# A change to a kernel

A Trainium2 kernel in Tile for eight cores. Each change is traced through the code before it is run; then its result is given, and at the end why.

## The inputs

From the reference program:

~~~python
D_MODEL = 2048
BATCH = 1
SEQ = 256
DEPTH = 1
N_META = 16
POOL_WINDOWS = (2, 4, 8, 16)
POOL_GROUP = 256
POOL_WIDTH = POOL_GROUP * len(POOL_WINDOWS)
MLA_HEADS = 16
Q_LORA = 512
KV_LORA = 512
QK_NOPE = 128
QK_ROPE = 64
V_DIM = 128
QK_DIM = QK_NOPE + QK_ROPE
MLA_WIDTH = MLA_HEADS * V_DIM
ROPE_THETA = 10000.0
SOFTMAX_SCALE = QK_DIM ** -0.5
D_FF = 5632
Q_BLOCK = 128
EPS = 1e-6
SPLITS = (POOL_WIDTH,
          POOL_WIDTH + Q_LORA,
          POOL_WIDTH + Q_LORA + KV_LORA,
          POOL_WIDTH + Q_LORA + KV_LORA + QK_ROPE,
          POOL_WIDTH + Q_LORA + KV_LORA + QK_ROPE + D_MODEL)
IN_COLS = POOL_WIDTH + Q_LORA + KV_LORA + QK_ROPE + 2 * D_MODEL
kernel_name = 'hybrid_pool_mla_macaron_block'
_drawn_inputs = setup_float32
def setup_float32(seed: int = 0) -> dict:
    key = jax.random.key(0)
    ks = jax.random.split(key, 32)
    def dense(k, shape, fan_in):
        return jax.random.normal(k, shape, jnp.float32) * (fan_in ** -0.5)
    def gain(k, shape):
        return 1.0 + 0.1 * jax.random.normal(k, shape, jnp.float32)
    return {
        'x': jax.random.normal(ks[0], (BATCH, SEQ, D_MODEL), jnp.float32),
        'meta_tokens': jax.random.normal(ks[1], (N_META, D_MODEL), jnp.float32),
        'norm_ffn1_pre': gain(ks[2], (DEPTH, D_MODEL)),
        'norm_ffn1_post': gain(ks[3], (DEPTH, D_MODEL)),
        'ffn1_w_gu': dense(ks[4], (DEPTH, D_MODEL, 2 * D_FF), D_MODEL),
        'ffn1_w_down': dense(ks[5], (DEPTH, D_FF, D_MODEL), D_FF),
        'norm_mix_pre': gain(ks[6], (DEPTH, D_MODEL)),
        'norm_mix_post': gain(ks[7], (DEPTH, D_MODEL)),
        'w_in': dense(ks[8], (DEPTH, D_MODEL, IN_COLS), D_MODEL),
        'pool_w': dense(ks[9], (DEPTH, len(POOL_WINDOWS), POOL_GROUP, POOL_GROUP), POOL_GROUP),
        'pool_scale': gain(ks[10], (DEPTH, POOL_WIDTH)),
        'w_pool_o': dense(ks[11], (DEPTH, POOL_WIDTH, D_MODEL), POOL_WIDTH),
        'q_a_norm': gain(ks[12], (DEPTH, Q_LORA)),
        'w_q_b': dense(ks[13], (DEPTH, Q_LORA, MLA_HEADS * QK_DIM), Q_LORA),
        'kv_a_norm': gain(ks[14], (DEPTH, KV_LORA)),
        'w_kv_b': dense(ks[15], (DEPTH, KV_LORA, MLA_HEADS * (QK_NOPE + V_DIM)), KV_LORA),
        'w_mla_o': dense(ks[16], (DEPTH, MLA_WIDTH, D_MODEL), MLA_WIDTH),
        'w_out': dense(ks[17], (DEPTH, D_MODEL, D_MODEL), D_MODEL),
        'norm_ffn2_pre': gain(ks[18], (DEPTH, D_MODEL)),
        'norm_ffn2_post': gain(ks[19], (DEPTH, D_MODEL)),
        'ffn2_w_gu': dense(ks[20], (DEPTH, D_MODEL, 2 * D_FF), D_MODEL),
        'ffn2_w_down': dense(ks[21], (DEPTH, D_FF, D_MODEL), D_FF),
    }
def setup_float32(seed=0):
    import zlib
    import numpy as np
    out = dict(_drawn_inputs(seed))
    spreads = {}
    factors = {'q_a_norm': 4.507, 'kv_a_norm': 3.482, 'pool_scale': 3.089}
    for name, (base, spread) in spreads.items():
        noise = np.random.default_rng([zlib.crc32(name.encode()), seed]).standard_normal(out[name].shape)
        drawn = base * np.exp(spread * noise) if base else spread * noise
        out[name] = __import__('jax').numpy.asarray(drawn.astype(out[name].dtype))
    for name, factor in factors.items():
        out[name] = (out[name] * factor).astype(out[name].dtype)
    return out
def setup_inputs():
    return {k: jnp.asarray(v).astype(jnp.bfloat16) for k, v in setup_float32(0).items()}
~~~

## The kernel

This version passes the check below.

~~~python
import numpy as np
import ml_dtypes
from concourse import mybir
import concourse.bass as bass
BF = mybir.dt.bfloat16
F32 = mybir.dt.float32
ALU = mybir.AluOpType
ACT = mybir.ActivationFunctionType
C8 = ("core_a", "core_b", "hbm")
G = [list(range(8))]
D = 2048
L = 272
HALF = [(0, 144), (144, 128)]
REAL = [(16, 128), (144, 128)]
EPS = 1e-6
SCALE = 192.0 ** -0.5
def input_shard_spec():
    last = (None, None, C8)
    return {
        "ffn1_w_down": last,
        "ffn2_w_down": last,
        "w_pool_o": last,
        "w_q_b": last,
        "w_kv_b": last,
        "w_mla_o": last,
        "w_out": last,
        "norm_ffn1_post": (None, C8),
        "norm_mix_pre": (None, C8),
        "norm_mix_post": (None, C8),
        "norm_ffn2_pre": (None, C8),
        "norm_ffn2_post": (None, C8),
        "q_a_norm": (None, C8),
        "kv_a_norm": (None, C8),
    }
def _consts():
    ident = np.eye(128, dtype=np.float32)
    k = np.arange(128)
    mask = np.where(k[None, :] <= k[:, None], 0.0, -1e30).astype(np.float32)
    maskT = mask
    pos = np.arange(L, dtype=np.float32)
    inv = (10000.0 ** (-np.arange(0, 64, 2, dtype=np.float32) / 64)).astype(np.float32)
    ang = (pos[:, None] * inv[None, :]).astype(np.float32)
    ang = np.concatenate([ang, ang], axis=1)
    cos, sin = np.cos(ang).T, np.sin(ang).T
    sgn = np.where(np.arange(64) < 32, -1.0, 1.0)[:, None]
    sinm = sin * sgn
    cc = np.concatenate([cos, cos], 0)
    ss = np.concatenate([sinm, sinm], 0)
    selkv = np.zeros((128, 128), np.float32)
    selkv[1:16:2, :] = 1.0 / 512
    sel2 = np.zeros((128, 2), np.float32)
    sel2[0:16:2, 0] = 1.0 / 512
    sel2[1:16:2, 1] = 1.0 / 512
    selc = np.concatenate([selkv[0:16], sel2[0:16]], axis=1).astype(np.float32)
    tabs = np.concatenate([cc, ss], axis=1).astype(ml_dtypes.bfloat16)
    bfc = np.concatenate([ident.astype(ml_dtypes.bfloat16), maskT.astype(ml_dtypes.bfloat16)], axis=1)
    pt = np.zeros((8, 4 + L), np.float32)
    for c in range(8):
        w = (2, 4, 8, 16)[c // 2]
        for j in range(4):
            pt[c, j] = 1.0 if w >= (2 << j) else 0.0
        pt[c, 4:] = 1.0 / np.minimum(np.arange(1, L + 1), w)
    pt = np.repeat(pt[:, None, :], 128, axis=1)
    return bfc, tabs, selc, np.ascontiguousarray(pt.astype(np.float32))
def kernel(tc, ins, outs):
    from contextlib import ExitStack
    nc = tc.nc
    out = outs[0]
    bfc_np, tab_np, sel_np, pt_np = _consts()
    bfc_d = nc.inline_tensor(bfc_np, name="bfc")
    tab_d = nc.inline_tensor(tab_np, name="tabs")
    sel_d = nc.inline_tensor(sel_np, name="selc")
    pt_d = nc.inline_tensor(pt_np, name="ptab")
    psp = nc.sync.partition_id()
    E = mybir.EngineType
    with ExitStack() as es:
        wp = es.enter_context(tc.sbuf_pool(name="w", bufs=1))
        dp = es.enter_context(tc.sbuf_pool(name="dest", bufs=1))
        sp = es.enter_context(tc.sbuf_pool(name="sb", bufs=1))
        tp = es.enter_context(tc.sbuf_pool(name="tmp", bufs=2))
        pp = es.enter_context(tc.psum_pool(name="ps", bufs=1))
        V, A, Sq, P = nc.vector, nc.scalar, nc.sync, nc.gpsimd
        mm = nc.tensor.matmul
        uid = [0]
        def acc(shape, dt=F32):
            uid[0] += 1
            return pp.tile(shape, dt, name=f"acc{uid[0]}", tag="acc", bufs=6)
        def aux(shape, dt=F32):
            uid[0] += 1
            return pp.tile(shape, dt, name=f"aux{uid[0]}", tag="aux", bufs=2)
        def tmp(shape, dt=F32):
            uid[0] += 1
            if len(shape) == 2 and shape[1] <= 2:
                return tp.tile(shape, dt, name=f"t{uid[0]}", tag="tiny", bufs=12)
            k = "tf" if dt == F32 else "tb"
            return tp.tile(shape, dt, name=f"t{uid[0]}", tag=k, bufs=5 if dt == F32 else 6)
        def src(shape, name):
            return sp.tile(shape, BF, name=name, tag="src", bufs=5)
        def sbt(shape, dt, name):
            return sp.tile(shape, dt, name=name)
        def run(passes, side=()):
            side = list(side)
            for i, f in enumerate(passes):
                while side and side[0][0] <= i:
                    side.pop(0)[1]()
                f()
            for _, f in side:
                f()
        def ps_pass(*a, **k):
            return lambda: mm(*a, **k)
        chain = []
        flight = [100.0]
        def load(dst, srcap):
            i = Sq.dma_start(out=dst, in_=srcap)
            ins_ = getattr(i, "ins", i)
            n = 1
            for d in dst.shape:
                n *= d
            cost = n * 2 / 330e3 * (2.0 if dst.shape[-1] < 256 else 1.0)
            left = flight[0] - cost
            for prev, c in reversed(chain):
                left -= c
                if left < 0:
                    tc.add_manual_dep(ins_, prev.name, mybir.DependencyInfo(mybir.DependencyClass.Sync, mybir.DependencyReason.DATA), reason="bounded queue")
                    break
            chain.append((ins_, cost))
        es.enter_context(tc.manual_schedule(engines={E.PE, E.Activation}))
        x, meta = ins["x"], ins["meta_tokens"]
        xt = [wp.tile([128 if i else 16, D], BF, name=f"x{i}", tag=f"wd{i}") for i in range(3)]
        bfc = sbt([128, 256], BF, "bfcs")
        tabs = sbt([128, 2 * L], BF, "tabss")
        selc = sbt([16, 130], F32, "selcs")
        gv1 = sbt([16, 128], BF, "gv1")
        gv = sbt([17, 128], BF, "gv")
        xsa = sbt([128, 3, 256], BF, "xsa")
        xs = [xsa[0:16, 0, :], xsa[:, 1, :], xsa[:, 2, :]]
        ptab = sbt([128, 4 + L], F32, "ptabs")
        g2b = sbt([128, 256], BF, "g2b")
        A.dma_start(out=bfc[:], in_=bfc_d[:, :])
        Sq.dma_start(out=xt[1][:], in_=x[0, 0:128, :])
        Sq.dma_start(out=gv1[:], in_=ins["norm_ffn1_pre"][0, :].rearrange("(a b) -> a b", a=16))
        Sq.dma_start(out=xt[2][:], in_=x[0, 128:256, :])
        A.dma_start(out=xt[0][:], in_=meta[:, :])
        A.preload_act_table_set("natural_log_exp_and_others")
        def load_consts():
            row = 0
            for nm in ("norm_ffn1_post", "norm_mix_pre", "norm_mix_post", "norm_ffn2_pre"):
                P.dma_start(out=gv[row : row + 2, :], in_=ins[nm][0, :].rearrange("(a b) -> a b", a=2))
                row += 2
            P.dma_start(out=gv[8:16, :], in_=ins["pool_scale"][0, :].rearrange("(a b) -> a b", a=8))
            P.dma_start(out=gv[16:17, 0:64], in_=ins["q_a_norm"][:, :])
            P.dma_start(out=gv[16:17, 64:128], in_=ins["kv_a_norm"][:, :])
            P.dma_start(out=selc[:], in_=sel_d[:, :])
            load(xs[0], meta[:, bass.ds(psp * 256, 256)])
            load(xs[1], x[0, 0:128, bass.ds(psp * 256, 256)])
            load(xs[2], x[0, 128:256, bass.ds(psp * 256, 256)])
            load(tabs[:], tab_d[:, :])
            load(ptab[:], pt_d[bass.ds(psp, 1), :, :].rearrange("a p n -> (a p) n"))
            load(g2b[:], ins["norm_ffn2_post"][0:1, :].broadcast_to([128, 256]))
        ident = bfc[:, 0:128]
        mask = bfc[:, 128:256]
        selkv = selc[:, 0:128]
        sel2 = selc[:, 128:130]
        cosT = tabs[:, 0 * L : 1 * L]
        sinT = tabs[:, 1 * L : 2 * L]
        onesf = sbt([128, 128], F32, "onesf")
        V.memset(onesf[:], 1.0)
        onesd = sbt([8, 128], F32, "onesd")
        V.memset(onesd[:], 1.0 / D)
        eps = sbt([128, 1], F32, "eps")
        V.memset(eps[:], EPS)
        ones_b = sbt([128, 1], BF, "ones_b")
        V.memset(ones_b[:], 1.0)
        blk_b = sbt([128, 2], BF, "blk_b")
        V.memset(blk_b[:], 0.0)
        V.memset(blk_b[0:64, 0:1], 1.0)
        V.memset(blk_b[64:128, 1:2], 1.0)
        u_sb = sbt([128, 16 + L], F32, "u_sb")
        V.memset(u_sb[:, 0:16], 0.0)
        ssx = sbt([128, 3], F32, "ssx")
        V.memset(ssx[:], 1.0)
        identf = sbt([128, 128], F32, "identf")
        V.tensor_copy(identf[:], ident)
        def load_gu(w, i, by_columns):
            wr = w[0, :, :].rearrange("(k p) n -> p k n", p=128)
            t = wp.tile([128, 16, 1408], BF, name=f"wgu{i}", tag="wgu")
            def g(ks, a, b):
                load(t[:, ks, a:b], wr[:, ks, bass.ds(psp * 704 + a, b - a)])
            def u(ks, a, b):
                load(t[:, ks, 768 + a : 768 + b], wr[:, ks, bass.ds(psp * 704 + 5632 + a, b - a)])
            def rest(ks):
                load(t[:, ks, 704:768], wr[:, ks, bass.ds(psp * 704 + 5632 + 640, 64)])
            if by_columns:
                for k in range(4):
                    ks = slice(4 * k, 4 * k + 4)
                    g(ks, 0, 256)
                    u(ks, 0, 256)
            for k2 in range(8):
                ks = slice(2 * k2, 2 * k2 + 2)
                a = 256 if by_columns else 0
                g(ks, a, 704)
                u(ks, a, 640)
                rest(ks)
            return t
        MS = (0, 1, 2, 5, 3, 4)
        def load_down(w, i):
            wr = w[0, :, :].rearrange("(c k) n -> k c n", c=8)
            wc = w[0, :, :].rearrange("(c k) n -> c k n", c=8)
            tiles = [None] * 6
            for t in MS:
                wt = wp.tile([128, 8 if t < 5 else 4, 256], BF, name=f"wd{i}_{t}", tag=f"wd{t}")
                if t < 5:
                    for ch in range(2):
                        cs = slice(ch * 4, ch * 4 + 4)
                        load(wt[:, cs, :], wr[t * 128 : t * 128 + 128, cs, :])
                else:
                    load(wt[:].rearrange("p j n -> p (j n)"), wc[:, 640:704, :].rearrange("c (k j) n -> c k (j n)", j=4))
                tiles[t] = wt
            return tiles
        def load_sq(w, name, nk, slot):
            r = w[0, :, :].rearrange("(k p) n -> p k n", p=128)
            ts = []
            for k in range(0, nk, 8):
                t = wp.tile([128, 8, 256], BF, name=f"{name}{k}", tag=f"wd{slot + k // 8}")
                for k4 in range(2):
                    load(t[:, k4 * 4 : k4 * 4 + 4, :], r[:, k + k4 * 4 : k + k4 * 4 + 4, :])
                ts.append(t)
            return lambda k, cols: ts[k // 8][:, k % 8, cols]
        def down_passes(ps_of, w, hid, feature_major):
            n = 44
            i = 0
            for t in MS:
                for c in range(8 if t < 5 else 4):
                    yield t, c, dict(start=i == 0, stop=i == n - 1)
                    i += 1
        xg = wp.tile([128, 16, L], BF, name="xg", tag="wqkv")
        wgu1 = load_gu(ins["ffn1_w_gu"], 1, False)
        load_consts()
        shared = []
        def dest(shape, dt, name):
            t = dp.tile(shape, dt, name=name)
            shared.append(t)
            return t
        hid_d = [dest([128, 8 if m < 5 else 4, L], BF, f"hid_d{m}") for m in range(6)]
        st_d = [[dest([8, n], F32, f"st_d{j}_{h}") for h, (s, n) in enumerate(HALF)] for j in range(2)]
        hg_d = [dest([128, 8, 2 * n], BF, f"hg_d{h}") for h, (s, n) in enumerate(HALF)]
        cq_d = [dest([128, 4, n], BF, f"cq_d{h}") for h, (s, n) in enumerate(HALF)]
        ck_d = [dest([128, 4, n], BF, f"ck_d{h}") for h, (s, n) in enumerate(HALF)]
        cs_d = [dest([16, n], F32, f"cs_d{h}") for h, (s, n) in enumerate(HALF)]
        d_d = [dest([128, 8, 128], BF, f"d_d{h}") for h in range(2)]
        of_d = [dest([128, 8, 256], BF, f"of_d{h}") for h in range(2)]
        o_d = [t[:, :, 0:256] for t in of_d]
        fs_d = [dest([128, 8, 1], F32, f"fs_d{h}") for h in range(2)]
        y_d = [t[:, :, 0:256] for t in hg_d]
        cc = es.enter_context(tc.collective(replica_groups=G, shared_outs=[t[:] for t in shared], sems=48))
        sem_i = [0]
        def bcast(dst, s_ap, pat="R p f -> S p R f", sizes=None):
            s = cc.sems[sem_i[0]]
            sem_i[0] += 1
            inc = cc.remote_dma_broadcast_einops(dst, s_ap, remote_sem=s, repeat=pat, sizes=sizes)
            cc.wait_inc(s, inc, acquire=[dst])
        PACK = "R (p j) f -> S (R p) j f"
        ROW = "R p f -> S (R p) f"
        tb = [(0, 0, 16), (1, 16, 128), (2, 144, 128)]
        gpre = sbt([128, 16], F32, "gpre")
        def xpose(i, s, kh):
            ps = acc([128, 8, 128], BF)
            for k in range(8):
                kt = kh * 8 + k
                nc.tensor.transpose(ps[:, k, :], xt[i][:, kt * 128 : kt * 128 + 128], ident)
            if (i, kh) == (1, 0):
                gps = aux([128, 16], BF)
                nc.tensor.transpose(gps[:], gv1[:], ident[0:16, 0:16])
                V.tensor_copy(gpre[:], gps[:])
            dst = xg[:, kh * 8 : kh * 8 + 8, s : s + 128]
            if (i, kh) == (1, 1):
                for k in range(8):
                    A.mul(dst[:, k, :], ps[:, k, :], gpre[:, 8 + k : 9 + k])
            else:
                V.tensor_tensor(dst, ps[:], gpre[:, kh * 8 : kh * 8 + 8].unsqueeze(2).broadcast_to([128, 8, 128]), ALU.mult)
        xpose(1, 16, 0)
        xpose(1, 16, 1)
        xpose(2, 144, 0)
        ps = aux([128, 16, 16], BF)
        for kt in range(16):
            nc.tensor.transpose(ps[:, kt, :], xt[0][:, kt * 128 : kt * 128 + 128], ident[0:16, 0:16])
        V.tensor_tensor(xg[:, :, 0:16], ps[:], gpre[:].unsqueeze(2).broadcast_to([128, 16, 16]), ALU.mult)
        xpose(2, 144, 1)
        r1 = sbt([128, L], F32, "r1")
        def x_stats():
            for i, s, n in tb:
                j = wp.tile([128, D], BF, name=f"junk{i}", tag="wd3")
                A.activation(j[0:n, :], xt[i][:], ACT.Square, accum_out=ssx[0:n, i : i + 1])
            lnx = sbt([128, 3], F32, "lnx")
            A.activation(lnx[:], ssx[:], ACT.Ln, scale=1.0 / D, bias=eps[:])
            rx = sbt([128, 3], F32, "rx")
            A.activation(rx[:], lnx[:], ACT.Exp, scale=-0.5)
            A.preload_act_table_set("silu_and_others")
            return rx
        def x_rstd(rx):
            r1p = aux([128, L])
            for i, s, n in tb:
                dg = tmp([128, 128])
                V.tensor_scalar(dg[0:n, 0:n], identf[0:n, 0:n], rx[0:n, i : i + 1], None, ALU.mult)
                mm(r1p[:, s : s + n], lhsT=onesf[0:n, :], rhs=dg[0:n, 0:n], start=True, stop=True)
            V.tensor_copy(r1[:], r1p[:])
        xT = sbt([128, 2, L], BF, "xT")
        gcol = sbt([128, 17], F32, "gcol")
        gpost = sbt([128, 2], F32, "gpost")
        g2h = sbt([128, 256], F32, "g2h")
        def load_xT():
            for mf in range(2):
                ps = aux([128, L], BF)
                for i, s, n in tb:
                    nc.tensor.transpose(ps[:, s : s + n], xs[i][:, mf * 128 : mf * 128 + 128], ident[0:n, 0:n])
                V.tensor_copy(xT[:, mf, :], ps[:])
            gps = aux([128, 17], BF)
            nc.tensor.transpose(gps[:], gv[:], ident[0:17, 0:17])
            V.tensor_copy(gcol[:], gps[:])
            V.tensor_scalar(gpost[:], gcol[:, 0:2], 0.5, None, ALU.mult)
            V.tensor_scalar(g2h[:], g2b[:], 0.5, None, ALU.mult)
        def gcols(m):
            return slice(m * 128, m * 128 + 128)
        def ucols(m):
            return slice(768 + m * 128, 768 + m * 128 + 128)
        LEFT = slice(640, 768)
        rx = x_stats()
        def up1(ms, side):
            pss = {m: [acc([128, L]), acc([128, L])] if m < 5 else [aux([128, L])] for m in ms}
            def passes():
                for kt in range(16):
                    f = dict(start=kt == 0, stop=kt == 15)
                    for m in ms:
                        for q, cols in enumerate((gcols(m), ucols(m)) if m < 5 else (LEFT,)):
                            yield ps_pass(pss[m][q][:], lhsT=wgu1[:, kt, cols], rhs=xg[:, kt, :], **f)
            run(passes(), side)
            for m in ms:
                p = 128 if m < 5 else 64
                gp, up = (pss[m][0][:], pss[m][1][:]) if m < 5 else (pss[m][0][0:64, :], pss[m][0][64:128, :])
                a = tmp([128, L])
                V.tensor_tensor(a[0:p, :], gp, r1[0:p], ALU.mult)
                b = tmp([128, L], BF)
                V.tensor_tensor(b[0:p, :], up, r1[128 - p : 128], ALU.mult)
                t = tmp([128, L], BF)
                A.activation(t[0:p, :], a[0:p, :], ACT.Silu)
                hd = sp.tile([p, L], BF, name=f"hida_{m}", tag="hid", bufs=6)
                V.tensor_tensor(hd[:], t[0:p, :], b[0:p, :], ALU.mult)
                if m < 5:
                    bcast(hid_d[m][:], hd[:])
                else:
                    bcast(hid_d[m][:], hd[:], PACK, dict(j=4))
        up1([0, 1, 2, 5], [(70, lambda: x_rstd(rx))])
        flight[0] = 4.0
        wd1 = load_down(ins["ffn1_w_down"], 1)
        flight[0] = 3.2
        wina = wp.tile([128, 16, 320], BF, name="wina")
        wing = wp.tile([128, 16, 512], BF, name="wing")
        wr = ins["w_in"][0, :, :].rearrange("(k p) n -> p k n", p=128)
        for c0, n, o in ((1024, 64, 0), (1536, 64, 64), (None, 64, 128), (0, 128, 192)):
            for kh in range(2):
                ks = slice(8 * kh, 8 * kh + 8)
                load(wina[:, ks, o : o + n], wr[:, ks, 2048:2112] if c0 is None else wr[:, ks, bass.ds(psp * n + c0, n)])
        wqr = wp.tile([128, 4, 2, 64], BF, name="wqr")
        up1([3], ())
        up1([4], [(10, load_xT)])
        A.preload_act_table_set("natural_log_exp_and_others")
        wqkv = wp.tile([128, 4, 896], BF, name="wqkv", tag="wqkv")
        wq_c = ins["w_q_b"][0, :, :].rearrange("(q j) n -> q j n", j=4)
        load(wqkv[:, :, 0:384], wq_c)
        for e in range(2):
            load(wqr[:, :, e, :], wq_c[:, :, e * 192 + 128 : e * 192 + 192])
        load(wqkv[:, :, 384:896], ins["w_kv_b"][0, :, :].rearrange("(q j) n -> q j n", j=4))
        for q, c in enumerate((2112, 4160)):
            for k4 in range(4):
                ks = slice(4 * k4, 4 * k4 + 4)
                load(wing[:, ks, q * 256 : q * 256 + 256], wr[:, ks, bass.ds(psp * 256 + c, 256)])
        def rstd_from(st, n, name):
            ps = aux([128, n])
            mm(ps[:], lhsT=onesd[:], rhs=st, start=True, stop=True)
            ln = tmp([128, 144])
            A.activation(ln[:, 0:n], ps[:], ACT.Ln, bias=eps[:])
            r = sp.tile([128, n], F32, name=name, tag=name if "rstd" in name else "rs", bufs=1 if "rstd" in name else 2)
            A.activation(r[:], ln[:, 0:n], ACT.Exp, scale=-0.5)
            return r
        def send_stats(v, n, st, name):
            ps = aux([1, n])
            sq = tmp([128, 2, n], BF)
            if isinstance(v, list):
                for i in range(2):
                    A.activation(sq[:, i, :], v[i], ACT.Square)
            else:
                A.activation(sq[:], v, ACT.Square)
            for i in range(2):
                mm(ps[:], lhsT=ones_b[:], rhs=sq[:, i, :], start=i == 0, stop=i == 1)
            s1 = sp.tile([1, n], F32, name=name, tag="row", bufs=3)
            A.copy(s1[:], ps[:])
            bcast(st, s1[:], ROW)
        h1 = [sbt([128, 2, n], F32, f"h1_{h}") for h, (s, n) in enumerate(HALF)]
        h2 = [sbt([128, 2, 128], F32, f"h2_{h}") for h in range(2)]
        rstd2 = [None, None]
        rstd3 = [None, None]
        def norm_add(ys, h, n, res, gp_cols, g_cols, hnew, dst, tag):
            st0, st1 = st_d[0][h][:, 0:n], st_d[1][h][:, 0:n]
            def one():
                send_stats(ys if isinstance(ys, list) else ys[:], n, st0, f"s1{tag}")
            def two():
                r = rstd_from(st0, n, f"r{tag}")
                hg = src([128, 2, n], f"hg{tag}")
                for mf in range(2):
                    t = tmp([128, 144])
                    V.scalar_tensor_tensor(t[:, 0:n], ys[mf] if isinstance(ys, list) else ys[:, mf, :], gp_cols[:, mf : mf + 1], r[:], ALU.mult, ALU.mult)
                    V.tensor_tensor(hnew[:, mf, :], t[:, 0:n], res[:, mf, :], ALU.add)
                    A.mul(hg[:, mf, :], hnew[:, mf, :], g_cols[:, mf : mf + 1])
                bcast(dst, hg[:].rearrange("p m n -> p (m n)"))
            def three():
                send_stats(hnew[:], n, st1, f"s2{tag}")
            return one, two, three
        def down1(side):
            seq = list(down_passes(None, None, None, True))
            ps = [[acc([128, n]) for _ in range(2)] for s, n in HALF]
            def passes():
                for part in (seq[:36], seq[36:]):
                    for h, (s, n) in enumerate(HALF):
                        for mf in range(2):
                            for t, c, f in part:
                                yield ps_pass(ps[h][mf][:], lhsT=wd1[t][:, c, mf * 128 : mf * 128 + 128], rhs=hid_d[t][:, c, s : s + n], **f)
            cs = [
                norm_add([p[:] for p in ps[h]], h, n, xT[:, :, s : s + n], gpost, gcol[:, 2:4], h1[h], hg_d[h][:], f"c{h}")
                for h, (s, n) in enumerate(HALF)
            ]
            run(passes(), side(cs))
            return cs
        kpe = [sbt([128, n], BF, f"kpe{h}") for h, (s, n) in enumerate(HALF)]
        kno = [sbt([128, 2, n], BF, f"kno{h}") for h, (s, n) in enumerate(HALF)]
        def hgk(h, kt):
            n = HALF[h][1]
            return hg_d[h][:, kt // 2, kt % 2 * n : kt % 2 * n + n]
        def rstd2_step(h):
            rstd2[h] = rstd_from(st_d[1][h][:], HALF[h][1], f"rstd2_{h}")
        def lat(h, side):
            s, n = HALF[h]
            cps, kps, ups = tiles = [acc([128, n]) for _ in range(3)]
            def passes():
                for kt in range(16):
                    for j, c in enumerate((0, 128, 192)):
                        yield ps_pass(tiles[j][:], lhsT=wina[:, kt, c : c + 128], rhs=hgk(h, kt), start=kt == 0, stop=kt == 15)
            run(passes(), side)
            r = rstd2[h]
            cg = src([128, n], f"cg{h}")
            V.scalar_tensor_tensor(cg[:], cps[:], gcol[:, 16:17], r[:], ALU.mult, ALU.mult)
            bcast(cq_d[h][:], cg[0:64, :], PACK, dict(j=4))
            bcast(ck_d[h][:], cg[64:128, :], PACK, dict(j=4))
            sq = tmp([128, 144], BF)
            A.activation(sq[:, 0:n], cps[:], ACT.Square)
            r2 = sp.tile([2, n], F32, name=f"r2{h}", tag="row2", bufs=2)
            A.activation(r2[:], r[0:2, :], ACT.Square)
            def stats():
                ps = aux([2, n])
                mm(ps[:], lhsT=blk_b[:], rhs=sq[:, 0:n], start=True, stop=True)
                s2 = sp.tile([2, n], F32, name=f"cs2{h}", tag="row", bufs=3)
                V.tensor_tensor(s2[:], ps[:], r2[:], ALU.mult)
                bcast(cs_d[h][:], s2[:], ROW)
            def pool():
                V.tensor_tensor(u_sb[:, 16 + s : 16 + s + n], ups[:], r[:], ALU.mult)
                rs, rn = REAL[h]
                cur, c0 = u_sb, 16
                for j, (sh, back) in enumerate(((1, 14), (2, 12), (4, 8), (8, 0))):
                    nx = tmp([128, 160])
                    w = rn + back
                    a = rs - back
                    V.scalar_tensor_tensor(nx[:, 0:w], cur[:, c0 + a - sh : c0 + a - sh + w], ptab[:, j : j + 1], cur[:, c0 + a : c0 + a + w], ALU.mult, ALU.add)
                    cur, c0 = nx, -a
                t = tmp([128, 128])
                V.tensor_tensor(t[:], cur[:, c0 + rs : c0 + rs + rn], ptab[:, 4 + rs : 4 + rs + rn], ALU.mult)
                dd = src([128, 128], f"dd{h}")
                V.tensor_tensor(dd[:], t[:], u_sb[:, 16 + rs : 16 + rs + rn], ALU.subtract)
                bcast(d_d[h][:], dd[:])
            def rope():
                k0 = tmp([64, 144])
                V.tensor_tensor(k0[:, 0:n], kps[0:64, :], r[0:64], ALU.mult)
                k1 = tmp([64, 144])
                V.tensor_tensor(k1[:, 0:n], k0[:, 0:n], cosT[0:64, s : s + n], ALU.mult)
                k2 = tmp([64, 144])
                V.tensor_tensor(k2[0:32, 0:n], k0[32:64, 0:n], sinT[0:32, s : s + n], ALU.mult)
                V.tensor_tensor(k2[32:64, 0:n], k0[0:32, 0:n], sinT[32:64, s : s + n], ALU.mult)
                V.tensor_tensor(kpe[h][0:64, :], k1[:, 0:n], k2[:, 0:n], ALU.add)
                V.tensor_tensor(kpe[h][64:128, :], k1[:, 0:n], k2[:, 0:n], ALU.add)
            return stats, pool, rope
        kt_tiles = [(0, 16), (16, 128), (144, 128)]
        vt = [None] * 3
        qn = [[None, None], [None, None]]
        qpe = [None, None]
        rq = [None, None]
        rkv = [None, None]
        cols = {}
        def keys_of(h):
            s, n = HALF[h]
            return [(i, a, b) for i, (a, b) in enumerate(kt_tiles) if s <= a < s + n]
        def c_stats(h):
            s, n = HALF[h]
            ps = aux([128, n])
            mm(ps[:], lhsT=selkv, rhs=cs_d[h][:], start=True, stop=True)
            ps2 = aux([128, 4])
            for q, (i, a, b) in enumerate(keys_of(h)):
                mm(ps2[0:b, 2 * q : 2 * q + 2], lhsT=cs_d[h][:, a - s : a - s + b], rhs=sel2, start=True, stop=True)
            ln = tmp([128, 144])
            A.activation(ln[:, 0:n], ps[:], ACT.Ln, bias=eps[:])
            rkv[h] = sp.tile([128, n], F32, name=f"rkv{h}", tag="rkv", bufs=1)
            A.activation(rkv[h][:], ln[:, 0:n], ACT.Exp, scale=-0.5)
            for q, (i, a, b) in enumerate(keys_of(h)):
                ln2 = tmp([128, 2])
                A.activation(ln2[0:b, :], ps2[0:b, 2 * q : 2 * q + 2], ACT.Ln, bias=eps[0:b])
                rc = sbt([128, 2], F32, f"rc{i}")
                A.activation(rc[0:b, :], ln2[0:b, :], ACT.Exp, scale=-0.5)
                cols[i] = rc
            rq[h] = sbt([128, 1], F32, f"qs{h}")
            V.tensor_scalar(rq[h][:], cols[h + 1][:, 0:1], SCALE, None, ALU.mult)
        def qkv(h, side=()):
            s, n = HALF[h]
            rs, rn = REAL[h]
            o = rs - s
            cq, ck = cq_d[h], ck_d[h]
            kts = keys_of(h)
            qp = acc([128, 2, rn])
            rp = acc([128, rn])
            kp = acc([128, 2, n])
            vps = {i: (acc if b == 128 else aux)([128, 256]) for i, a, b in kts}
            wq_r = wqkv[:, :, 0:384].rearrange("p j (e k) -> p j e k", e=2)
            wkv_r = wqkv[:, :, 384:896].rearrange("p j (e k) -> p j e k", e=2)
            def passes():
                f = [dict(start=j == 0, stop=j == 3) for j in range(4)]
                for hd in range(2):
                    for j in range(4):
                        yield ps_pass(qp[:, hd, :], lhsT=wq_r[:, j, hd, 0:128], rhs=cq[:, j, o : o + rn], **f[j])
                for j in range(4):
                    yield ps_pass(rp[:], lhsT=wqr[:, j].rearrange("p e k -> p (e k)"), rhs=cq[:, j, o : o + rn], **f[j])
                for hd in range(2):
                    for j in range(4):
                        yield ps_pass(kp[:, hd, :], lhsT=wkv_r[:, j, hd, 0:128], rhs=ck[:, j, :], **f[j])
                for i, a, b in sorted(kts, key=lambda k: -k[2]):
                    for j in range(4):
                        yield ps_pass(vps[i][0:b, :], lhsT=ck[:, j, a - s : a - s + b], rhs=wkv_r[:, j, :, 128:256], **f[j])
            run(passes(), side)
            q = sbt([128, 2, rn], BF, f"qn{h}")
            A.copy(q[:], qp[:])
            qn[h] = [q[:, hd, :] for hd in range(2)]
            q1 = tmp([128, 128])
            V.tensor_tensor(q1[:], rp[:], cosT[:, rs : rs + rn], ALU.mult)
            q2 = tmp([128, 128])
            for g in range(4):
                d, e = slice(32 * g, 32 * g + 32), slice(32 * (g ^ 1), 32 * (g ^ 1) + 32)
                V.tensor_tensor(q2[d, :], rp[e, :], sinT[d, rs : rs + rn], ALU.mult)
            qpe[h] = sbt([128, rn], BF, f"qpe{h}")
            V.tensor_tensor(qpe[h][:], q1[:], q2[:], ALU.add)
            V.tensor_tensor(kno[h][:], kp[:], rkv[h][:].unsqueeze(1).broadcast_to([128, 2, n]), ALU.mult)
            for i, a, b in kts:
                v = sbt([128, 256], BF, f"v{i}")
                A.mul(v[0:b, :], vps[i][0:b, :], cols[i][0:b, 1:2])
                vt[i] = v
        def attn(h):
            nk = HALF[h][0] + HALF[h][1]
            kts = [(i, a, b) for i, (a, b) in enumerate(kt_tiles) if a < nk]
            last = kts[-1]
            ps = [None, None]
            p = [None, None]
            pT = [None, None]
            osb = src([128, 2, 128], f"osb{h}")
            def scores():
                for hd in range(2):
                    ps[hd] = acc([128, nk])
                    for hh in range(h + 1):
                        s, n = HALF[hh]
                        rows = slice(hd * 64, hd * 64 + 64)
                        own = hh == h
                        mm(ps[hd][:, s : s + n], lhsT=qn[h][hd], rhs=kno[hh][:, hd, :], start=True, stop=False, skip_group_check=True)
                        mm(ps[hd][:, s : s + n], lhsT=qpe[h][rows, :], rhs=kpe[hh][rows, :], start=False, stop=not own, skip_group_check=True)
                        if own:
                            mm(ps[hd][:, last[1] : last[1] + 128], lhsT=ident, rhs=mask, start=False, stop=True, skip_group_check=True)
                for hd in range(2):
                    mx = tmp([128, 1])
                    V.reduce_max(mx[:], ps[hd][:], axis=mybir.AxisListType.X)
                    nb = tmp([128, 1])
                    V.tensor_scalar(nb[:], mx[:], rq[h][:], -1.0, ALU.mult, ALU.mult)
                    e = tmp([128, L])
                    sm = tmp([128, 1])
                    A.activation(e[:, 0:nk], ps[hd][:], ACT.Exp, scale=rq[h][:], bias=nb[:], accum_out=sm[:])
                    rs = tmp([128, 1])
                    V.reciprocal(rs[:], sm[:])
                    p[hd] = tmp([128, L], BF)
                    A.mul(p[hd][:, 0:nk], e[:, 0:nk], rs[:])
            def flip():
                for hd in range(2):
                    tps = aux([128, 3, 128], BF)
                    pT[hd] = sp.tile([128, 3, 128], BF, name=f"pT{h}{hd}", tag="pT", bufs=2)
                    for i, a, b in kts:
                        nc.tensor.transpose(tps[0:b, i, :], p[hd][:, a : a + b], ident)
                    V.tensor_copy(pT[hd][0:16, 0, :], tps[0:16, 0, :])
                    nf = len(kts) - 1
                    A.copy(pT[hd][:, 1 : 1 + nf, :], tps[:, 1 : 1 + nf, :])
            def pv():
                ops = acc([128, 2, 128])
                for hd in range(2):
                    for i, a, b in kts:
                        mm(ops[:, hd, :], lhsT=vt[i][0:b, hd * 128 : hd * 128 + 128], rhs=pT[hd][0:b, i, :], start=i == 0, stop=i == len(kts) - 1)
                A.copy(osb[:], ops[:])
                bcast(o_d[h], osb[:].rearrange("p m n -> p (m n)"))
            return scores, flip, pv
        sig = [sbt([128, 4, 128], F32, f"sig{h}") for h in range(2)]
        def sigmoid(dst, z, e):
            A.activation(e, z, ACT.Exp, scale=-1.0)
            V.tensor_scalar(e, e, 1e30, 1.0, ALU.min, ALU.add)
            A.activation(e, e, ACT.Ln)
            A.activation(dst, e, ACT.Exp, scale=-1.0)
        def gates(h, q, side=()):
            s, n = HALF[h]
            rs, rn = REAL[h]
            o = rs - s
            ps = acc([128, 2, 128])
            def passes():
                for j in range(2):
                    c = q * 256 + j * 128
                    for kt in range(16):
                        yield ps_pass(ps[:, j, :], lhsT=wing[:, kt, c : c + 128], rhs=hgk(h, kt)[:, o : o + rn], start=kt == 0, stop=kt == 15)
            run(passes(), side)
            z = tmp([128, 2, 128])
            V.tensor_tensor(z[:], ps[:], rstd2[h][:, o : o + rn].unsqueeze(1).broadcast_to([128, 2, rn]), ALU.mult)
            e = tmp([128, 2, 128])
            sigmoid(sig[h][:, 2 * q : 2 * q + 2, :], z[:], e[:])
        ypg = [sbt([128, 2, 128], F32, f"ypg{h}") for h in range(2)]
        def pool_mix(h):
            ysc = sp.tile([128, 8, 128], BF, name=f"ysc{h}", tag="ysc", bufs=1)
            for g2 in range(2):
                ps = acc([128, 4, 128])
                for q in range(4):
                    g, mo = g2 * 2 + q // 2, q % 2
                    for kk in range(2):
                        mm(ps[:, q, :], lhsT=wpw[:, g * 2 + kk, mo * 128 : mo * 128 + 128], rhs=d_d[h][:, g * 2 + kk, :], start=kk == 0, stop=kk == 1)
                V.tensor_tensor(ysc[:, g2 * 4 : g2 * 4 + 4, :], ps[:], gcol[:, 8 + g2 * 4 : 12 + g2 * 4].unsqueeze(2).broadcast_to([128, 4, 128]), ALU.mult)
            return ysc
        def pool_out(h, ysc):
            ps = acc([128, 2, 128])
            for mf in range(2):
                for k in range(8):
                    mm(ps[:, mf, :], lhsT=wpo(k, slice(mf * 128, mf * 128 + 128)), rhs=ysc[:, k, :], start=k == 0, stop=k == 7)
            V.tensor_tensor(ypg[h][:], ps[:], sig[h][:, 0:2, :], ALU.mult)
        def sq_passes(ps, w, rhs):
            for mf in range(2):
                for kt in range(16):
                    yield ps_pass(ps[:, mf, :], lhsT=w(kt, slice(mf * 128, mf * 128 + 128)), rhs=rhs[:, kt // 2, kt % 2 * 128 : kt % 2 * 128 + 128], start=kt == 0, stop=kt == 15)
        def mla_out(h, side=()):
            ysb = src([128, 2, 128], f"ysb{h}")
            ps = acc([128, 2, 128])
            run(sq_passes(ps, wmo, o_d[h]), side)
            t = tmp([128, 2, 128])
            V.tensor_tensor(t[:], ps[:], sig[h][:, 2:4, :], ALU.mult)
            V.tensor_tensor(ysb[:], t[:], ypg[h][:], ALU.add)
            bcast(y_d[h], ysb[:].rearrange("p m n -> p (m n)"))
        def wout(h, side=()):
            o = REAL[h][0] - HALF[h][0]
            ps = acc([128, 2, 128])
            run(sq_passes(ps, wou, y_d[h]), side)
            return norm_add(ps, h, 128, h1[h][:, :, o : o + 128], gcol[:, 4:6], gcol[:, 6:8], h2[h], o_d[h], f"h{h}")
        h2t = [None, None]
        def h2tok(h):
            hb = tmp([128, 2, 128], BF)
            V.tensor_copy(hb[:], h2[h][:])
            ps = aux([128, 256], BF)
            for mf in range(2):
                nc.tensor.transpose(ps[:, mf * 128 : mf * 128 + 128], hb[:, mf, :], ident)
            t = sbt([128, 256], BF, f"h2t{h}")
            V.tensor_copy(t[:], ps[:])
            h2t[h] = t
        def rstd3_step(h):
            rstd3[h] = rstd_from(st_d[1][h][:, 0:128], 128, f"rstd3_{h}")
        def up2(h, m, side=(), silu=True):
            s = REAL[h][0]
            ps = acc([128, 2, 128])
            cs = (gcols(m), ucols(m)) if m < 5 else (LEFT,)
            def passes():
                for q, cols in enumerate(cs):
                    for kt in range(16):
                        yield ps_pass(ps[:, q, :], lhsT=wgu2[:, kt, cols], rhs=o_d[h][:, kt // 2, kt % 2 * 128 : kt % 2 * 128 + 128], start=kt == 0, stop=kt == 15)
            run(passes(), side)
            p = 128 if m < 5 else 64
            r = rstd3[h]
            ab = tmp([128, 2, 128])
            if m < 5:
                V.tensor_tensor(ab[:], ps[:], r[:].unsqueeze(1).broadcast_to([128, 2, 128]), ALU.mult)
            else:
                V.tensor_tensor(ab[0:64, 0, :], ps[0:64, 0, :], r[0:64], ALU.mult)
                V.tensor_tensor(ab[0:64, 1, :], ps[64:128, 0, :], r[0:64], ALU.mult)
            hd = sp.tile([p, 128], BF, name=f"hidb{h}_{m}", tag="hid", bufs=6)
            t = tmp([128, 128])
            if silu:
                A.activation(t[0:p, :], ab[0:p, 0, :], ACT.Silu)
                V.tensor_tensor(hd[:], t[0:p, :], ab[0:p, 1, :], ALU.mult)
            else:
                gu = tmp([128, 128])
                V.tensor_tensor(gu[0:p, :], ab[0:p, 0, :], ab[0:p, 1, :], ALU.mult)
                e1 = tmp([128, 128])
                sigmoid(t[0:p, :], ab[0:p, 0, :], e1[0:p, :])
                V.tensor_tensor(hd[:], gu[0:p, :], t[0:p, :], ALU.mult)
            dst = hid_d[m][:, :, s : s + 128]
            if m < 5:
                bcast(dst, hd[:])
            else:
                bcast(dst, hd[:], PACK, dict(j=4))
        def down2(h, side=()):
            s = REAL[h][0]
            ps = acc([128, 256])
            run((ps_pass(ps[:], lhsT=hid_d[t][:, c, s : s + 128], rhs=wd2[t][:, c, :], **f) for t, c, f in down_passes(None, None, None, False)), side)
            sq = tmp([128, 256], BF)
            sf = tmp([128, 1])
            A.activation(sq[:], ps[:], ACT.Square, accum_out=sf[:])
            bcast(fs_d[h][:], sf[:])
            t = tmp([128, 256])
            V.tensor_tensor(t[:], ps[:], g2h[:], ALU.mult)
            return t
        def final(h, t):
            ss = sbt([128, 1], F32, f"fss{h}")
            V.reduce_sum(ss[:], fs_d[h][:], axis=mybir.AxisListType.XY)
            ln = tmp([128, 1])
            A.activation(ln[:], ss[:], ACT.Ln, scale=1.0 / D, bias=eps[:])
            r = tmp([128, 1])
            A.activation(r[:], ln[:], ACT.Exp, scale=-0.5)
            o = src([128, 256], f"fin{h}")
            V.scalar_tensor_tensor(o[:], t[:], r[:], h2t[h][:], ALU.mult, ALU.add)
            bcast(o_d[h], o[:])
            for q in range(2):
                ts = slice(q * 64, q * 64 + 64)
                (Sq, A)[q].dma_start(out=out[0, h * 128 + q * 64 : h * 128 + q * 64 + 64, :].rearrange("t (c n) -> t c n", c=8), in_=o_d[h][ts])
        def warm(n):
            ps = aux([128, 128])
            for _ in range(n):
                mm(ps[:], lhsT=ident, rhs=ident, start=True, stop=True)
        c0, c1 = down1(lambda cs: [(170, cs[0][0])])
        wpw = wp.tile([128, 8, 256], BF, name="wpw", tag="wd0")
        for g2 in range(2):
            load(wpw[:, g2 * 4 : g2 * 4 + 4, :], ins["pool_w"][0, g2 * 2 : g2 * 2 + 2, :, :].rearrange("g (k p) n -> p (g k) n", p=128))
        wpo = load_sq(ins["w_pool_o"], "wpo", 8, 1)
        wmo = load_sq(ins["w_mla_o"], "wmo", 16, 2)
        wou = load_sq(ins["w_out"], "wou", 16, 4)
        wgu2 = load_gu(ins["ffn2_w_gu"], 2, True)
        warm(6)
        c1[0]()
        warm(20)
        c0[1]()
        warm(8)
        c1[1]()
        warm(10)
        c0[2]()
        warm(8)
        c1[2]()
        stats0, pool0, rope0 = lat(0, [(40, lambda: rstd2_step(0))])
        stats1, pool1, rope1 = lat(1, [(8, stats0), (40, lambda: rstd2_step(1))])
        rope0()
        qkv(0, [(8, stats1), (16, lambda: c_stats(0))])
        a0 = attn(0)
        pool0()
        gates(0, 0, [(18, a0[0])])
        gates(0, 1, [(28, a0[1])])
        rope1()
        qkv(1, [(8, a0[2]), (20, lambda: c_stats(1))])
        a1 = attn(1)
        ysc = pool_mix(0)
        pool1()
        a1[0]()
        pool_out(0, ysc)
        mla_out(0, [(20, a1[1])])
        gates(1, 0, [(4, a1[2])])
        gates(1, 1)
        d0 = wout(0)
        ysc = pool_mix(1)
        d0[0]()
        pool_out(1, ysc)
        mla_out(1, [(16, d0[1])])
        warm(10)
        d0[2]()
        warm(10)
        up2(0, 0, [(24, lambda: rstd3_step(0))], False)
        d1 = wout(1)
        wd2 = load_down(ins["ffn2_w_down"], 2)
        up2(0, 1, [(10, d1[0])], False)
        up2(0, 2, [(12, d1[1])], False)
        up2(0, 3, [(16, d1[2])], False)
        up2(0, 5, [(8, lambda: h2tok(0))], False)
        up2(0, 4, [(10, lambda: rstd3_step(1))], False)
        A.preload_act_table_set("silu_and_others")
        up2(1, 0, [(8, lambda: h2tok(1))])
        for m in MS[1:]:
            up2(1, m)
        A.preload_act_table_set("natural_log_exp_and_others")
        t0 = down2(0)
        final(0, t0)
        t1 = down2(1)
        final(1, t1)
~~~

## The check

Each version is built for the chip and then run in the instruction-level simulator with its race detector on. The run must end, and the outputs must be finite and agree with the reference within bounds. A version can fail by a data race, a semaphore race, a deadlock, NaN or inf, wrong values, a read of memory that it has not written, or a refusal by the build. The simulator fills memory that was never written with NaN and refuses most reads of bytes that still belong to an earlier tile. Tile gives a tile its slot at its first write; tiles of one tag take their slots in the order in which the code first writes them, while other ready work may be reordered; a deadlock over slots is found when the kernel is built.

## Change 1, to the kernel above

~~~diff
--- before.py
+++ after.py
@@ -45,6 +45,7 @@
     sgn = np.where(np.arange(64) < 32, -1.0, 1.0)[:, None]
     sinm = sin * sgn
     cc = np.concatenate([cos, cos], 0)
+    sinm = np.concatenate([sinm[32:], sinm[:32]], 0)
     ss = np.concatenate([sinm, sinm], 0)
     selkv = np.zeros((128, 128), np.float32)
     selkv[1:16:2, :] = 1.0 / 512
@@ -94,6 +95,9 @@
                 return tp.tile(shape, dt, name=f"t{uid[0]}", tag="tiny", bufs=12)
             k = "tf" if dt == F32 else "tb"
             return tp.tile(shape, dt, name=f"t{uid[0]}", tag=k, bufs=5 if dt == F32 else 6)
+        def ptmp(shape):
+            uid[0] += 1
+            return tp.tile(shape, F32, name=f"t{uid[0]}", tag="tp", bufs=4)
         def src(shape, name):
             return sp.tile(shape, BF, name=name, tag="src", bufs=5)
         def sbt(shape, dt, name):
@@ -132,7 +136,7 @@
         selc = sbt([16, 130], F32, "selcs")
         gv1 = sbt([16, 128], BF, "gv1")
         gv = sbt([17, 128], BF, "gv")
-        xsa = sbt([128, 3, 256], BF, "xsa")
+        xsa = sp.tile([128, 3, 256], BF, name="xsa", tag="ysc", bufs=1)
         xs = [xsa[0:16, 0, :], xsa[:, 1, :], xsa[:, 2, :]]
         ptab = sbt([128, 4 + L], F32, "ptabs")
         g2b = sbt([128, 256], BF, "g2b")
@@ -179,7 +183,7 @@
         V.memset(u_sb[:, 0:16], 0.0)
         ssx = sbt([128, 3], F32, "ssx")
         V.memset(ssx[:], 1.0)
-        identf = sbt([128, 128], F32, "identf")
+        identf = sp.tile([128, 128], F32, name="identf", tag="h1_1", bufs=1)
         V.tensor_copy(identf[:], ident)
         def load_gu(w, i, by_columns):
             wr = w[0, :, :].rearrange("(k p) n -> p k n", p=128)
@@ -251,7 +255,7 @@
         of_d = [dest([128, 8, 256], BF, f"of_d{h}") for h in range(2)]
         o_d = [t[:, :, 0:256] for t in of_d]
         fs_d = [dest([128, 8, 1], F32, f"fs_d{h}") for h in range(2)]
-        y_d = [t[:, :, 0:256] for t in hg_d]
+        y_d = [t[:, :, 0:256] for t in (hg_d[0], hid_d[4])]
         cc = es.enter_context(tc.collective(replica_groups=G, shared_outs=[t[:] for t in shared], sems=48))
         sem_i = [0]
         def bcast(dst, s_ap, pat="R p f -> S p R f", sizes=None):
@@ -286,7 +290,7 @@
             nc.tensor.transpose(ps[:, kt, :], xt[0][:, kt * 128 : kt * 128 + 128], ident[0:16, 0:16])
         V.tensor_tensor(xg[:, :, 0:16], ps[:], gpre[:].unsqueeze(2).broadcast_to([128, 16, 16]), ALU.mult)
         xpose(2, 144, 1)
-        r1 = sbt([128, L], F32, "r1")
+        r1 = sp.tile([128, L], F32, name="r1", tag="h1_0", bufs=1)
         def x_stats():
             for i, s, n in tb:
                 j = wp.tile([128, D], BF, name=f"junk{i}", tag="wd3")
@@ -395,7 +399,7 @@
             s1 = sp.tile([1, n], F32, name=name, tag="row", bufs=3)
             A.copy(s1[:], ps[:])
             bcast(st, s1[:], ROW)
-        h1 = [sbt([128, 2, n], F32, f"h1_{h}") for h, (s, n) in enumerate(HALF)]
+        h1 = [sp.tile([128, 2, n], F32, name=f"h1_{h}", tag=f"h1_{h}", bufs=1) for h, (s, n) in enumerate(HALF)]
         h2 = [sbt([128, 2, 128], F32, f"h2_{h}") for h in range(2)]
         rstd2 = [None, None]
         rstd3 = [None, None]
@@ -476,15 +480,15 @@
                 V.tensor_tensor(dd[:], t[:], u_sb[:, 16 + rs : 16 + rs + rn], ALU.subtract)
                 bcast(d_d[h][:], dd[:])
             def rope():
-                k0 = tmp([64, 144])
+                k0 = ptmp([128, 160])[0:64, 0:144]
                 V.tensor_tensor(k0[:, 0:n], kps[0:64, :], r[0:64], ALU.mult)
-                k1 = tmp([64, 144])
-                V.tensor_tensor(k1[:, 0:n], k0[:, 0:n], cosT[0:64, s : s + n], ALU.mult)
-                k2 = tmp([64, 144])
-                V.tensor_tensor(k2[0:32, 0:n], k0[32:64, 0:n], sinT[0:32, s : s + n], ALU.mult)
-                V.tensor_tensor(k2[32:64, 0:n], k0[0:32, 0:n], sinT[32:64, s : s + n], ALU.mult)
-                V.tensor_tensor(kpe[h][0:64, :], k1[:, 0:n], k2[:, 0:n], ALU.add)
-                V.tensor_tensor(kpe[h][64:128, :], k1[:, 0:n], k2[:, 0:n], ALU.add)
+                k1 = ptmp([128, 160])[0:64, 0:144]
+                P.tensor_tensor(k1[:, 0:n], k0[:, 0:n], cosT[0:64, s : s + n], ALU.mult)
+                k2 = ptmp([128, 160])[0:64, 0:144]
+                P.tensor_tensor(k2[0:32, 0:n], k0[32:64, 0:n], sinT[32:64, s : s + n], ALU.mult)
+                P.tensor_tensor(k2[32:64, 0:n], k0[0:32, 0:n], sinT[0:32, s : s + n], ALU.mult)
+                P.tensor_tensor(kpe[h][0:64, :], k1[:, 0:n], k2[:, 0:n], ALU.add)
+                P.tensor_tensor(kpe[h][64:128, :], k1[:, 0:n], k2[:, 0:n], ALU.add)
             return stats, pool, rope
         kt_tiles = [(0, 16), (16, 128), (144, 128)]
         vt = [None] * 3
@@ -549,7 +553,7 @@
             q2 = tmp([128, 128])
             for g in range(4):
                 d, e = slice(32 * g, 32 * g + 32), slice(32 * (g ^ 1), 32 * (g ^ 1) + 32)
-                V.tensor_tensor(q2[d, :], rp[e, :], sinT[d, rs : rs + rn], ALU.mult)
+                V.tensor_tensor(q2[d, :], rp[e, :], sinT[e, rs : rs + rn], ALU.mult)
             qpe[h] = sbt([128, rn], BF, f"qpe{h}")
             V.tensor_tensor(qpe[h][:], q1[:], q2[:], ALU.add)
             V.tensor_tensor(kno[h][:], kp[:], rkv[h][:].unsqueeze(1).broadcast_to([128, 2, n]), ALU.mult)
@@ -747,36 +751,32 @@
         c0[1]()
         warm(8)
         c1[1]()
-        warm(10)
-        c0[2]()
-        warm(8)
-        c1[2]()
-        stats0, pool0, rope0 = lat(0, [(40, lambda: rstd2_step(0))])
+        warm(45)
+        stats0, pool0, rope0 = lat(0, [(4, c0[2]), (12, c1[2]), (46, lambda: rstd2_step(0))])
         stats1, pool1, rope1 = lat(1, [(8, stats0), (40, lambda: rstd2_step(1))])
         rope0()
         qkv(0, [(8, stats1), (16, lambda: c_stats(0))])
         a0 = attn(0)
         pool0()
-        gates(0, 0, [(18, a0[0])])
+        gates(0, 0, [(20, a0[0])])
+        rope1()
         gates(0, 1, [(28, a0[1])])
-        rope1()
         qkv(1, [(8, a0[2]), (20, lambda: c_stats(1))])
         a1 = attn(1)
+        pool1()
         ysc = pool_mix(0)
-        pool1()
         a1[0]()
         pool_out(0, ysc)
-        mla_out(0, [(20, a1[1])])
-        gates(1, 0, [(4, a1[2])])
-        gates(1, 1)
+        mla_out(0, [(24, a1[1])])
+        gates(1, 0, [(6, a1[2])])
+        ysc = pool_mix(1)
         d0 = wout(0)
-        ysc = pool_mix(1)
-        d0[0]()
+        gates(1, 1, [(10, d0[0])])
         pool_out(1, ysc)
-        mla_out(1, [(16, d0[1])])
-        warm(10)
+        mla_out(1, [(0, d0[1])])
+        warm(14)
         d0[2]()
-        warm(10)
+        warm(8)
         up2(0, 0, [(24, lambda: rstd3_step(0))], False)
         d1 = wout(1)
         wd2 = load_down(ins["ffn2_w_down"], 2)
~~~

### Trace

1. The diff, hunk by hunk.
- `_consts`: `sinm` has its two 32-row halves swapped before `ss` is built.
- `ptmp`: new tag "tp", 4 slots, F32.
- `xsa` moves to tag "ysc", `identf` to "h1_1" and `r1` to "h1_0"; `h1` tiles name those tags.
- `y_d[1]` becomes `hid_d[4][:, :, 0:256]` instead of `hg_d[1]`.
- `rope`: temporaries from `ptmp`; five operations move from V to P; the sine rows are re-indexed.
- `qkv`: `sinT[d]` becomes `sinT[e]`.
- The main sequence: `c0[2]`, `c1[2]` go inside `lat(0)`; `rope1`, `pool1`, `pool_mix(1)`, `gates(1, 1)`, `d0[0]` and `d0[1]` move; warm counts change.

2. Sine signs. The new row i of each 64 holds the old row i+32 mod 64. In `rope`, `k2[0:32]` multiplies `k0[32:64]` by `sinT[32:64]`, the old rows 0:32, which is what it used before. `k2[32:64]` uses new rows 0:32, the old 32:64. In `qkv`, g=0 has d=0:32, e=32:64, so new e is old d; g=1 reads new 0:32, old 32:64; g=2 and g=3 repeat this in the upper copy of `ss`. No other reader of `sinT` exists. Values are unchanged.

3. Are the P operands legal? `kps` is PSUM, and its read stays on V: `V.tensor_tensor(k0[:, 0:n], kps[0:64, :], ...)`. P touches only `k0`, `k1`, `k2`, `cosT`, `sinT` and `kpe`, all SBUF, so the Trainium skill's GPSIMD page, which denies that engine PSUM, is met. Both inputs of each P operation start at the same partition: 0/0, 32/32, 0/0, 0/0, 0/0. Outputs start at 0, 32 or 64. Three operations write other partitions than they read (32 to 0, 0 to 32, 0 to 64). The skill says that each core works on its native 16 partitions for `tensor_tensor`, and does not say whether a shifted output is refused. This leaves a residual doubt.

4. Can a Pool instruction read stale `k2`? The skill's GPSIMD page warns that consecutive Pool instructions are no barrier between cores. The `kpe` adds read `k1` and `k2` written by P just before. These are tracked tile accesses, so the read-after-write dependency is on record and Tile is responsible for its semaphore. `k0[:, 0:n]` covers 144 or 128 columns written by V; `k2` rows 0:32 and 32:64 are both written before the add. No unwritten byte is read.

5. "tp" slots: each `rope` writes three tiles into four slots. The second `rope` takes the fourth slot for `k0` and needs the first `rope`'s tiles back for `k1`, `k2`. Those are freed by the first `rope`'s own adds, which wait on nothing later. No cycle.

6. Space: "tp" adds 4 x 160 x 4 = 2560 bytes. `xsa` gives back 1536 (below `ysc`'s 2048), `identf` 512 (below `h1_1`'s 1024) and `r1` 1088 (below `h1_0`'s 1152), together 3136. The kernel shrinks by 576 bytes per partition.

7. Shared slots: does an earlier tile outlive the next one's first write?
- `xsa` is last read in `load_xT`, inside `up1([4])`; `ysc` is first written in `pool_mix(0)`.
- `identf` is last read in `x_rstd`, pass 70 of the first `up1`; `h1_1` is first written by `c1[1]`.
- `r1` is last read after `up1([4])`; `h1_0` is first written by `c0[1]`, after `down1`.

Write order agrees with slot order in all three.

8. `y_d[1]` in `hid_d[4]`, first direction: can a peer's `bcast(y_d[h], ...)` of `mla_out(1)` land while this core still reads `hid_d[4]` in `down1`? The sender first needed the statistics and `hg` of every core, sent after that core's `down1` sums were complete. The order holds.

9. Second direction: `up2(0, 4)` sends into `hid_d[4][:, :, 16:144]`. Can it land on a core still reading `y_d[1]` in `wout(1)`? Each core sends `s1h1` in `d1[0]`, from squares of the finished `wout(1)` sum. A sender runs `d1[1]` at pass 12 of `up2(0, 2)`; its `mm(ps[:], lhsT=onesd[:], rhs=st, ...)` needs all eight rows. `up2(0, 3)`, `up2(0, 5)`, then `up2(0, 4)` follow on PE, whose matmuls the skill's TensorE page gives as completing in program order. So the send follows every peer's read. `up2(1, 4)`, into 144:272, is later still. Had block 4 been sent in `up2(0, 0)`, the order would be missing; it is not.

10. Why `hg_d[1]` could no longer serve: `gates(1, 1)` reads `hg_d[1]` after `wout(0)`. With the new place nothing writes `hg_d[1]` after `c1[1]`, so that read has no later remote writer. `y_d[0]` stays in `hg_d[0]`, last read by `gates(0, 1)`. A peer's `mla_out(0)` needs `o_d[0]` from all cores, sent by `a0[2]` at pass 8 of `qkv(1)`, behind `gates(0, 1)` on PE. Ordered.

11. `lat(0)` has 48 passes. At 4 and 12 `c0[2]` and `c1[2]` send from `h1`, already written; at 46 `rstd2_step(0)` waits for `st_d[1][0]`, before the loop ends. Could PE block on `hg_d[0]` before `c0[2]` and deadlock? `hg_d[0]` needs only every core's `c0[1]`, issued before `warm(8)`. "row" has three slots, taken by s1c0, s1c1, s2c0; s2c1 takes one whose send depends on nothing later. Closed.

12. Moved side work.
- `rope1` earlier releases `kps` of half 1 before `qkv(1)`.
- `pool1` now precedes `pool_mix(0)`, still after `pool0`, which fills the `u_sb` history it reads.
- `pool_mix(1)` takes the single `ysc` slot after `pool_out(0)` has read the old one.
- `pool_out(1)` reads `sig[1][:, 0:2]` from `gates(1, 0)`; `mla_out(1)` reads `sig[1][:, 2:4]` from `gates(1, 1)`. Both are written earlier.

13. PSUM slots. In `qkv(1)` tiles `qp`, `rp`, `kp`, `vps` and `ops` make five, with `ups` of half 1 the sixth; `pool1` depends only on `lat(1)` and may drain it. From `wout(0)` to `d0[1]` one bank is held, while `gates(1, 1)`, `pool_out(1)` take one each. `mla_out(1, [(0, d0[1])])` runs `d0[1]` before its first matmul, and that waits for peers' `d0[0]`, issued at pass 10 of `gates(1, 1)`. No circle of waits.

14. `d0[1]` sends into `o_d[0]`. A peer's last read of attention output there is `mla_out(0)`, before the `wout(0)` statistics that `d0[1]` awaits. Ordered.

15. Weighing. The riskiest new access is the `hid_d[4]` reuse, closed by the `onesd` matmul in `d1[1]` ahead of `up2(0, 4)`. The doubt that remains is the shifted P outputs in step 3. No fault was found, and the forecast is a pass.

Verdict before the run: it passes the check (chance of passing: 85 in 100).

### Result

The version passed the check.

## Why change 1 passed

A near version failed with a data race:

~~~text
concourse.bass_interp.WorkerRaceCondition: Worker process crashed during simulation: 1 (exit code 1), 2 (exit code 1), 3 (exit code 1), 4 (exit code 1), 5 (exit code 1), 6 (exit code 1), 7 (exit code 1), 8 (exit code 1)
Worker 1 raised bass_rust.RaceCondition: Multi-core race on hg_d1_199: prior op issued by core 0, current op issued by core 2 (detected on core 0)
WRITE(hg_d1_199) without proper synchronization with prior op READ(hg_d1_199) which is core 0 PE instruction #1836, but this WRITE is only synchronized with core 0 PE instructions through #1814.
[cut]
~~~

From that version to this one:

~~~diff
--- before.py
+++ after.py
@@ -256,5 +256,5 @@
         o_d = [t[:, :, 0:256] for t in of_d]
         fs_d = [dest([128, 8, 1], F32, f"fs_d{h}") for h in range(2)]
-        y_d = [t[:, :, 0:256] for t in hg_d]
+        y_d = [t[:, :, 0:256] for t in (hg_d[0], hid_d[4])]
         cc = es.enter_context(tc.collective(replica_groups=G, shared_outs=[t[:] for t in shared], sems=48))
         sem_i = [0]
~~~

The riskiest access is the `y_d[1]` broadcast of `mla_out(1)`, because `gates(1, 1, [(10, d0[0])])` now reads `hg_d[1]` after `wout(0)`. A peer sends once its `d0[1]` has every core's `d0[0]` statistics, and these leave at pass 10 of 32. That orders passes 0 to 9 and the two statistics matmuls, and leaves passes 10 to 31, 22 reads, unordered.

The near version kept `y_d` in `hg_d` and was refused on `hg_d1`: core 2's write was synchronized with core 0's PE only through #1814, while the read was #1836. The gap is 22: #1814 is likely the second statistics matmul and #1836 one of the gate passes after it; the message names neither.

`(hg_d[0], hid_d[4])` removes that writer. The rule comes from the message: a remote write must be synchronized with the owner's earlier read.

The original kernel had the same `y_d` line, but there `gates(1, 1)` preceded `d0[0]` on PE, so its statistics came after every gate read.

The new place holds on both sides. `mla_out(1)` follows every core's `hg`, sent after `down1`. `up2(0, 4)` follows `d1[1]` on PE, whose `onesd` matmul needs every core's squares of `wout(1)`. The pass is a simulator result; a chip is not run.

The trace in hindsight. The forecast was right, by the real cause. Step 10 names the late `gates(1, 1)` read of `hg_d[1]`; steps 8 and 9 close the new place.

Step 8 is false in part: "statistics and hg of every core, sent after that core's `down1` sums were complete". `c0[0]` leaves at pass 170 of 176, with six passes of half 1 left, and these read `hid_d[4]`, the last block in `MS`. The `hg` sends, after `down1`, carry the order, so the conclusion stands.

Two smaller slips change no conclusion. In step 5 the adds free the first `rope`'s `k1` tile, but its `k0` tile is freed by the `k2` multiplies before them. Step 13's "`pool1` depends only on `lat(1)`" is false of `pool1` as a whole, which also reads `u_sb` columns that `pool0` writes, as step 12 says; it is true of its first operation, the one that drains `ups`.

The result settles step 3's doubt as to this check: the build accepted the shifted Pool outputs.

To carry over. When a matmul reading a shared buffer is moved past the statistics send that peers wait for before overwriting that buffer, count which of its passes come after the send; those need another order or another buffer.
